# A change to a kernel

A Trainium2 kernel in raw Bass. Each change is traced through the code before it is run; then its result is given, and at the end why.

## The inputs

From the reference program:

~~~python
D_MODEL = 1024
BATCH = 1
SEQ = 1024
DEPTH = 1
DEC_BATCH = 1
DEC_SEQ = 32
PAST_LEN = 128
CHUNK = 64
Q_BLOCK = 128
RMS_EPS = 1e-6
NEG_INF = -1e30
MLA_HEADS = 8
QK_NOPE = 64
QK_ROPE = 32
QK_DIM = QK_NOPE + QK_ROPE
V_DIM = 64
Q_LORA = 256
KV_LORA = 128
ROPE_BASE = 10000.0
ATTN_SCALE = QK_DIM ** -0.5
RWKV_HEADS = 8
RWKV_HEAD = 64
RWKV_DIM = RWKV_HEADS * RWKV_HEAD
W_LORA = 64
A_LORA = 64
G_LORA = 128
LN_X_EPS = 64e-5
N_BRANCH = 2
BRANCH_DIM = 512
MLA_COLS = Q_LORA + KV_LORA + QK_ROPE
RWKV_COLS = 3 * RWKV_DIM + W_LORA + A_LORA + G_LORA
GATE_COLS = N_BRANCH * D_MODEL
IN_COLS = MLA_COLS + RWKV_COLS + GATE_COLS
N_GROUPS = 4
EXPERTS_PER_GROUP = 8
N_EXPERTS = N_GROUPS * EXPERTS_PER_GROUP
EXPERT_FF = 256
TOP_K = 2
MOE_BLOCK = 128
kernel_name = "hybrid_mla_rwkv7_hiermoe_stream_step"
~~~

The reference program's inputs, by name, type and shape:

~~~text
x_prompt: float32 [1, 1024, 1024]
x_sample: float32 [1, 32, 1024]
cache_kv_latent: float32 [1, 1, 128, 128]
cache_k_rope: float32 [1, 1, 128, 32]
state_wkv: float32 [1, 1, 8, 64, 64]
state_shift: float32 [1, 1, 1, 1792]
norm_mix_g: float32 [1, 1024]
w_in: float32 [1, 1024, 4256]
q_norm_g: float32 [1, 256]
w_uq: float32 [1, 256, 8, 96]
kv_norm_g: float32 [1, 128]
w_ukv: float32 [1, 128, 8, 128]
q_head_norm_g: float32 [1, 96]
k_head_norm_g: float32 [1, 96]
rwkv_mu: float32 [1, 1792]
rwkv_w0: float32 [1, 512]
rwkv_w2: float32 [1, 64, 512]
rwkv_a0: float32 [1, 512]
rwkv_a2: float32 [1, 64, 512]
rwkv_g2: float32 [1, 128, 512]
rwkv_k_k: float32 [1, 512]
rwkv_k_a: float32 [1, 512]
rwkv_r_k: float32 [1, 8, 64]
rwkv_lnx_g: float32 [1, 512]
rwkv_lnx_b: float32 [1, 512]
w_out: float32 [1, 2, 512, 1024]
norm_ffn_g: float32 [1, 1024]
w_router_group: float32 [1, 1024, 4]
b_router_group: float32 [1, 4]
w_router_expert: float32 [1, 1024, 4, 8]
b_router_expert: float32 [1, 4, 8]
w_expert_gate: float32 [1, 32, 1024, 256]
w_expert_up: float32 [1, 32, 1024, 256]
w_expert_down: float32 [1, 32, 256, 1024]
~~~

## The kernel

This version passes the check below. Parts that the changes do not touch are left out, as marked.

~~~python
import math
from contextlib import ExitStack
import concourse.bass as bass
from concourse import mybir
F32 = mybir.dt.float32
I32 = mybir.dt.int32
U32 = mybir.dt.uint32
ALU = mybir.AluOpType
ACT = mybir.ActivationFunctionType
AX = mybir.AxisListType.X
P = 128
D = 1024
DC = D // P
SEQ, DEC, PAST = 1024, 32, 128
NPT = SEQ // P
NT = NPT + 1
PAST_TILE = NT
EPS = 1e-6
H, NOPE, ROPE, VD = 8, 64, 32, 64
HALF = ROPE // 2
QK = NOPE + ROPE
QL, KL = 256, 128
MLA = QL + KL + ROPE
NEG = -1e30
HB = H // 2
RD, RH = 512, 64
ZC = 1792
ZT = ZC // P
W_LORA = 64
PAIRS = RD // P
# ... lines 31 to 39 left out
START = 1
class InOrder:
    def __init__(self, eng, sem):
        self.eng, self.sem, self.n = eng, sem, 0
    def __call__(self, ins):
        self.n += 1
        ins.then_inc(self.sem, 1)
        self.eng.wait_ge(self.sem, self.n)
    def lap(self):
        self.eng.sem_clear(self.sem)
# ... lines 50 to 54 left out
def goes_on(eng, sem):
    eng.sem_inc(sem, 1)
def prime(nc, sems):
    with nc.Block() as block:
        @block.sync
        def _(sp):
            for s in sems:
                sp.sem_inc(s, START)
def give_back(nc, sems):
    with nc.Block() as block:
        @block.sync
        def _(sp):
            for s in sems:
# ... lines 68 to 74 stand in the diff
        sems = []
        def sem(n):
            sems.append(c.enter_context(nc.semaphore("a_" + n)))
            return sems[-1]
        banks = [c.enter_context(nc.psum_tensor(f"a_ps{i}", [P, 512], F32)) for i in range(8)]
# ... lines 80 to 84 left out
        ident = sb("ident", [P, P])
# ... lines 86 to 88 left out
        g_head = sb("g_head", [P, 2, QK])
        mu = sb("mu", [P, ZT])
        shift_in = sb("shift_in", [P, ZT])
        trigs = sb("trigs", [P, NT + 1, ROPE])
# ... lines 93 to 99 stand in the diff
        zlast = sb("zlast", [P, 2, ZT])
        zm = sb("zm", [P, ZT, P])
# ... lines 102 to 114 left out
        (w_in, first_in, past_in, consts_in, ones_set, dve_step,
         x_squared, r_ms, r_root, r_ready, spread_done, h_ready, z_done, z_copied, zm_ready, row_kept,
         p1_done, p1_copied, lat_ss, lat_ms, lat_root, c_ready, cT_done, cT_copied, qkv_done, qkv_copied, head_ms, head_root,
         qk_ready, qkT_done, qkT_copied, lat_stored, v_stored, qk_stored, zm_stored, shift_stored) = (sem(n) for n in (
# ... lines 119 to 122 left out
        x_in, xT_in, h_stored = ([sem(f"{n}{j}") for j in range(2)] for n in ("x_in", "xT_in", "h_stored"))
# ... lines 124 to 128 left out
        PAST_T = -1
# ... lines 130 to 134 left out
        def _(sp):
            def load_x(t):
                if t >= 2:
                    sp.wait_ge(x_squared, t - 1)
# ... lines 139 to 143 left out
            def store_h(t):
                sp.wait_ge(h_ready, t + 1)
                sp.dma_start(io["hT_d"][t], hT[t % 2][:]).then_inc(h_stored[t % 2], 16)
# ... lines 147 to 150 left out
            def store_v(t):
                sp.wait_ge(qkv_copied, turn(t) + 1)
                sp.dma_start(io["v_d"][t if t >= 0 else PAST_TILE], v[:]).then_inc(v_stored, 16)
            def store_qk(t):
                sp.wait_ge(qkT_copied, turns_before(t + 1))
                if t != PAST_T:
                    sp.dma_start(io["qT_d"][t], qkT[:, 0:H, :]).then_inc(qk_stored, 16)
                sp.dma_start(io["kT_d"][t if t >= 0 else PAST_TILE], qkT[:, H:, :]).then_inc(qk_stored, 16)
# ... lines 159 to 164 stand in the diff
            load_x(0)
            load_xT(0)
            sp.dma_start(g_mix[:], io["norm_mix_g"]).then_inc(first_in, 16)
            sp.dma_start(wkv[:], io["w_ukv"]).then_inc(first_in, 16)
            for dst, src in ((wq[:], io["w_uq"]), (trigs[:], io["trig"].rearrange("t p n -> p t n")),
# ... lines 170 to 174 left out
                sp.dma_start(dst, src).then_inc(consts_in, 16)
# ... lines 176 to 185 left out
            for t in range(NT):
# ... lines 187 to 191 left out
                    load_xT(t + 3)
                if t >= 1:
# ... lines 194 to 199 stand in the diff
                sp.dma_start(io["shift"][g], zlast[:, g, :]).then_inc(shift_stored, 16)
            sp.wait_ge(h_stored[0], 16 * ((NT + 1) // 2))
            sp.wait_ge(h_stored[1], 16 * (NT // 2))
# ... lines 203 to 205 left out
            sp.wait_ge(zm_stored, 16 * NT)
            sp.wait_ge(shift_stored, 32)
        @block.gpsimd
        def _(pool):
# ... lines 210 to 212 left out
        def _(dve):
            step = InOrder(dve, dve_step)
            def root_mean(t):
                dve.wait_ge(x_squared, t + 1)
                dve.tensor_scalar(rs[:, t:t + 1], rs[:, t:t + 1], 1.0 / D, EPS, ALU.mult, ALU.add).then_inc(r_ms, 1)
# ... lines 218 to 301 left out
            dve.wait_ge(consts_in, 16 * 8)
# ... lines 303 to 316 left out
            shifted(NT - 1)
        @block.scalar
# ... lines 319 to 325 stand in the diff
            def copy_p1(t):
                act.wait_ge(p1_done, t + 1)
                act.wait_ge(c_ready, turn(t))
                act.activation(p1[:], banks[P1_BANK][:, 0:MLA], ACT.Copy).then_inc(p1_copied, 1)
                act.wait_ge(p1_copied, t + 1)
                act.activation(p1sq[:], p1[:, 0:QL], ACT.Square, accum_out=ms[:, 0:1]).then_inc(lat_ss, 1)
                act.wait_ge(lat_ss, 2 * t + 1)
                act.activation(p1sq[:, 0:KL], p1[:, QL:QL + KL], ACT.Square, accum_out=ms[:, 1:2]).then_inc(lat_ss, 1)
# ... lines 334 to 336 left out
            def copy_z(t, n):
# ... lines 338 to 341 left out
                act.activation(z[t % 2][:, g:g + k, 1:], banks[Z_BANKS[n % 2]][:, 0:k * P].rearrange("p (a b) -> p a b", a=k),
                               ACT.Copy).then_inc(z_copied, 1)
# ... lines 344 to 348 left out
            def copy_qkv(t):
# ... lines 350 to 353 left out
                for n in range(2):
                    heads = slice(HB * n, HB * n + HB)
# ... lines 356 to 365 left out
            def copy_turned(t):
                if t != PAST_T:
                    act.wait_ge(qk_stored, 16 + 32 * t)
                first = H if t == PAST_T else 0
# ... lines 370 to 398 left out
        def _(pe):
# ... lines 400 to 434 left out
            def heads(t):
# ... lines 436 to 445 left out
            def turn_heads(t):
                pe.wait_ge(qk_ready, turn(t) + 1)
                first = H if t == PAST_T else 0
# ... lines 449 to 461 left out
            for t in range(NT):
# ... lines 463 to 467 left out
                heads(t)
                project_z(t, 2)
                project_z(t, 3)
# ... lines 471 to 477 stand in the diff
    UNITS, UW = 4, 512
    ITEMS = UNITS * NT
    LAST = NT - 1
    levels_of = lambda t: NL if t < LAST else sum(w < DEC for w in LEVELS)
    there = lambda t: 0 <= t < NT
    with ExitStack() as c:
        sb = lambda n, s: c.enter_context(nc.sbuf_tensor("b_" + n, s, F32))
        sems = []
        def sem(n):
            sems.append(c.enter_context(nc.semaphore("b_" + n)))
            return sems[-1]
        solve = c.enter_context(nc.psum_tensor("b_solve", [P, 2, 512], F32))
        banks = {i: c.enter_context(nc.psum_tensor(f"b_ps{i}", [P, 512], F32)) for i in range(2, 8)}
        paired = lambda i: banks[i][:].rearrange("p (a b) -> p a b", a=PAIRS)
        NORMS, XD, WY, C0, C1, FILL = range(2, 8)
# ... lines 493 to 512 stand in the diff
        kn = sb("kn", [P, PAIRS, P])
# ... lines 514 to 522 left out
        art = [sb(f"art{j}", [P, PAIRS, 2 * P]) for j in range(2)]
# ... lines 524 to 526 left out
        tok = [sb(f"tok{j}", [P, 3, RD]) for j in range(2)]
# ... lines 528 to 530 left out
        T = sb("T", [P, H, HALF_T])
# ... lines 532 to 534 left out
        L = [sb(f"L{i}", [P, H, Q if i < 2 else HALF_T]) for i in range(4)]
        low_of = lambda i: L[i % 2] if i < TURNED else L[i - 2]
# ... lines 537 to 559 stand in the diff
        def after(eng, sem, n):
            if n > 0:
# ... lines 562 to 567 stand in the diff
        def _(sp):
            def load_hT(q):
                after(sp, logits_done, q - 1)
                sp.dma_start(hT[q % 2][:], io["hT_d"][tile_of(q)]).then_inc(hT_in[q % 2], 16)
            def load_wg(u):
                after(sp, logits_done, (u - 1) * NT)
                col = u % 2 * D + u // 2 * UW
                sp.dma_start(wg[u % 2][:], io["w_gates"][:, :, col:col + UW]).then_inc(wg_in[u % 2], 16)
            def load_zm(n):
                after(sp, bon_done, n - 1)
                after(sp, v_turned, n - 1)
# ... lines 579 to 594 stand in the diff
            q = 0
            for s in range(-1, NT + 1):
                if s >= 2:
                    sp.wait_ge(out_ready, s - 1)
                    sp.dma_start(io["ob_d"][s - 2], y[:]).then_inc(ob_stored, 16)
                for _ in range(4):
                    if q < min(ITEMS, 3 + 4 * (s + 1)):
                        store_logits(q)
                        if q + 2 < ITEMS:
                            load_hT(q + 2)
                        if tile_of(q) == LAST and unit_of(q) + 2 < UNITS:
                            load_wg(unit_of(q) + 2)
                        q += 1
# ... lines 608 to 613 stand in the diff
            sp.dma_start(io["ob_d"][LAST], y[:]).then_inc(ob_stored, 16)
            sp.wait_ge(state_out, 2)
            sp.dma_start(io["wkv"][1], grown[:]).then_inc(state_stored, 16)
# ... lines 617 to 623 stand in the diff
            pool.memset(bias[:, 1:2], -CENTRE)
            pool.memset(one[:], 1.0)
            pool.memset(L[2][:], 0.0)
            pool.memset(S[0][:], 0.0).then_inc(set_done, 1)
        @block.vector
        def _(dve):
            step = InOrder(dve, dve_step)
            dve.wait_ge(consts_in, 16 * CONSTS)
            dve.wait_ge(set_done, 1)
# ... lines 633 to 635 left out
            heads = lambda a: spread(a.unsqueeze(2), [P, H, RH])
            def keys_squared(n):
                dve.wait_ge(zm_in[n % 2], 16 * (n // 2 + 1))
                after(dve, bon_done, n)
                step(dve.tensor_tensor(kk[:], k_of(n), col(k_k, PAIRS), ALU.mult))
                dve.tensor_tensor(kn[:], kk[:], kk[:], ALU.mult).then_inc(kk_sq, 1)
            def sums(n):
                dve.wait_ge(lora_done, n + 1)
                dve.tensor_tensor(sig[:], paired(C0), col(w0, PAIRS), ALU.add).then_inc(w_sum, 1)
# ... lines 645 to 653 left out
            def keys(n):
# ... lines 655 to 746 left out
            def merge(t, i):
# ... lines 748 to 755 left out
                flat = lambda n: solve[:, :, n * P:n * P + P].rearrange("p b (j i) -> p b j i", i=w)
# ... lines 757 to 799 left out
        def _(act):
# ... lines 801 to 815 left out
            def decay(n):
# ... lines 817 to 821 left out
                rows = P if n < LAST else DEC
# ... lines 823 to 832 left out
            def rows(n):
# ... lines 834 to 837 left out
            def bonus_factors(n):
                act.wait_ge(bon_done, n + 1)
                after(act, bonus_ready, n - 1)
                act.activation(bon[n % 2][:], banks[NORMS][:, 0:H], ACT.Copy).then_inc(bon_copied, 1)
            def copy_x(t):
                act.wait_ge(x_done, t + 1)
                act.activation(X[:], banks[XD][:], ACT.Copy).then_inc(x_copied, 1)
            def copy_w(t):
                act.wait_ge(w_done, t + 1)
                act.activation(W[:], banks[WY][:], ACT.Copy).then_inc(w_copied, 1)
            def copy_lower(t):
                act.wait_ge(merged, NL * t + NL - 1)
# ... lines 850 to 852 left out
                act.activation(U_right[HALF_T:, h:, :], U[t % 2][HALF_T:, 0:h, :], ACT.Copy).then_inc(lower_copied, 1)
            def copy_y(t):
                act.wait_ge(y_done, t + 1)
                after(act, ob_stored, 16 * t)
                act.activation(y[:], banks[WY][:].rearrange("p (h d) -> p h d", h=H), ACT.Copy).then_inc(y_copied, 1)
            def root(t):
                act.wait_ge(var_ready, t + 1)
                act.activation(st[:, 1], st[:, 1], ACT.Sqrt).then_inc(var_root, 1)
            done = [0]
# ... lines 862 to 878 stand in the diff
                        if there(t):
                            copy_x(t)
                    copy_logits_upto(issued)
# ... lines 882 to 901 left out
                    if there(s) and s < LAST and k == 10:
                        copy_lower(s)
        @block.tensor
# ... lines 905 to 926 stand in the diff
                for p in range(PAIRS):
                    cols = slice(p * P, (p + 1) * P)
                    pe.matmul(banks[C0][:, cols], wa2[0:W_LORA, cols], la[0:W_LORA, :], start=True, stop=True)
                    pe.matmul(banks[C1][:, cols], wa2[W_LORA:, cols], zms[n % 2][W_LORA:, 12, :], start=True, stop=True)
                pe.wait_ge(kk_sq, n + 1)
# ... lines 932 to 934 left out
                mm.then_inc(lora_done, 1)
            def gate(n):
                pe.wait_ge(w_sum, n + 1)
                pe.matmul(banks[C0][:], sg[:], g2[:], start=True, stop=True).then_inc(gate_done, 1)
            def values(n):
# ... lines 940 to 942 left out
                mm.then_inc(v_turned, 1)
            def rows(n):
                pe.wait_ge(inverse_ready, n + 1)
                pe.wait_ge(gate_copied, n + 1)
                pe.wait_ge(a_sum, n + 1)
                for p in range(PAIRS):
                    cols = slice(p * P, (p + 1) * P)
# ... lines 950 to 952 left out
            def bonus_factors(n):
                pe.wait_ge(feats_ready, n + 1)
                pe.wait_ge(nn_ready, n + 1)
                for p in range(PAIRS):
                    mm = pe.matmul(banks[NORMS][:, 2 * p:2 * p + 2], rkk[:, p, :], same_head[:, 0:P:RH], start=True, stop=True)
                mm.then_inc(bon_done, 1)
            def products(n, p):
# ... lines 960 to 964 left out
                for j in range(2):
                    bank = banks[(C0, C1)[j]]
                    f = slice(RH * j, RH * j + RH)
                    pe.matmul(bank[:, 0:2 * P], bt[f, p, :], art[n % 2][f, p, :], start=True, stop=True)
                    mm = pe.matmul(bank[:, 2 * P:], kt[f, p, :], art[n % 2][f, p, :], start=True, stop=True)
                mm.then_inc(gram_done, 1)
            def right_side(t):
# ... lines 972 to 978 stand in the diff
                            mm = pe.matmul(banks[XD][q, cols], M[t % 2][:, h, 1, 0:P][:, q], tok[t % 2][:, 2, cols],
                                           start=False, stop=(h % 2 == 1))
                mm.then_inc(x_done, 1)
            def solved(t):
                pe.wait_ge(x_copied, t + 1)
                pe.wait_ge(merged, NL * t + levels_of(t))
                pe.wait_ge(U_ready, TURNED * (t + 1))
                after(pe, y_copied, t)
                for h in range(H):
                    cols = slice(h * RH, (h + 1) * RH)
                    mm = pe.matmul(banks[WY][0:HALF_T, cols], U[t % 2][0:HALF_T, h, :], X[0:HALF_T, cols], start=True, stop=True)
                if t < LAST:
                    pe.wait_ge(lower_copied, t + 1)
                    for h in range(H):
                        cols = slice(h * RH, (h + 1) * RH)
                        mm = pe.matmul(banks[WY][HALF_T:, cols], U_right[:, h, :], X[:, cols], start=True, stop=True)
                mm.then_inc(w_done, 1)
            def state(t):
                real = P if t < LAST else DEC
# ... lines 998 to 1011 stand in the diff
                            pe.matmul(banks[WY][q, cols], M[t % 2][:, h, 0, P:][:, q], W[:, cols], start=False, stop=False)
                        for q in HALVES:
                            mm = pe.matmul(banks[WY][q, cols], M[t % 2][:, h, 1, P:][:, q], tok[t % 2][:, 2, cols],
                                           start=False, stop=(h % 2 == 1))
                mm.then_inc(y_done, 1)
            def low(t, i):
                if i == 0:
                    pe.wait_ge(T_ready, t + 1)
                else:
                    pe.wait_ge(merged, NL * t + i)
# ... lines 1022 to 1050 left out
            for s in range(-1, NT + 1):
                t, n = s - 1, s + 1
                for k in range(2 * NL):
# ... lines 1054 to 1069 left out
                    if there(n):
# ... lines 1071 to 1076 left out
                        if k == 7:
                            rows(n)
                        if k == 8:
# ... lines 1080 to 1086 stand in the diff
        sems = []
        def sem(n):
            sems.append(c.enter_context(nc.semaphore("c_" + n)))
            return sems[-1]
        ps = lambda n, s: c.enter_context(nc.psum_tensor("c_" + n, s, F32))
        score = [ps(f"score{i}", [P, 2, 512]) for i in range(2)]
# ... lines 1093 to 1101 stand in the diff
        total = sb("total", [P, 2])
        inv = sb("inv", [P, 1])
        out = [sb(f"out{j}", [P, NT, VD]) for j in range(2)]
        (const_in, score_done, score_free, top_ready, exp_done, turn_done, turn_dve, turn_act, probs_free, pv_done, acc_copied,
# ... lines 1106 to 1112 stand in the diff
        block = c.enter_context(nc.Block())
        keys = [[(k, P) for k in range(i + 1)] for i in range(NPT)] + [[(PAST_TILE, P), (NPT, DEC)]]
        width = [sum(n for _, n in ks) for ks in keys]
# ... lines 1116 to 1124 stand in the diff
            body(ROUNDS - 1, 0)
# ... lines 1126 to 1136 stand in the diff
                    sp.dma_start(keep["wo"][:, part, :], io["w_out"][:, part, :]).then_inc(keep["branch_weights_in"], 16)
                    sp.wait_ge(acc_copied, ROUND * u + STEPS * (j + 1) + START)
                    sp.dma_start(io["oa_d"][:, :, bass.ds(u * 2 + j, 1), :].rearrange("t p o n -> p t (o n)"),
                                 out[j][:]).then_inc(out_stored[j], 16)
# ... lines 1141 to 1147 stand in the diff
                sp.dma_start(io["h2_d"][NT + g], nothing[:]).then_inc(no_rows_set, 16)
                sp.dma_start(io["out"][NT + g], nothing[:]).then_inc(no_rows_set, 16)
# ... lines 1150 to 1154 left out
        def _(pool):
            pool.memset(nothing[:], 0.0).then_inc(nothing_set, 1)
        @block.vector
        def _(dve):
            step = InOrder(dve, dve_step)
            def maximum(u, p):
                b, s = p % 2, tile_of(p)
                sc = score[b][:].rearrange("p a n -> p (a n)")
                dve.wait_ge(score_done, ROUND * u + p + 1 + START)
# ... lines 1164 to 1166 left out
            def body(u, ahead):
                step.lap()
                for p in range(ROUND):
# ... lines 1170 to 1176 left out
                    else:
                        step(dve.tensor_copy(probsT[:, 0, :], turned[0][:, 0:P]))
                        dve.tensor_copy(probsT[0:DEC, 1, :], turned[0][0:DEC, P:2 * P]).then_inc(turn_dve, 1)
                    if p + 2 < ROUND + ahead:
                        maximum(u, p + 2)
                    dve.wait_ge(exp_done, G + 1 + START)
# ... lines 1183 to 1189 stand in the diff
            maximum(0, 0)
            maximum(0, 1)
            rounds(dve, body)
        @block.scalar
        def _(act):
# ... lines 1195 to 1197 left out
            def exponential(u, p):
# ... lines 1199 to 1203 left out
                act.activation(probs[b][:, 0:width[s]], score[b][:].rearrange("p a n -> p (a n)")[:, 0:width[s]],
                               ACT.Exp, bias=top[:, b:b + 1], accum_out=total[:, b:b + 1]).then_inc(exp_done, 1)
                act.wait_ge(exp_done, G + 1 + START)
                act.sem_inc(score_free, 1)
            def body(u, ahead):
                for p in range(ROUND):
# ... lines 1210 to 1213 left out
                    if n > 4:
                        act.wait_ge(turn_done, 2 * G + 2 + START)
                        act.wait_ge(pv_done, G + START)
                        act.activation(probsT[:, 4:n, :], turned[1][:, 0:(n - 4) * P], ACT.Copy).then_inc(turn_act, 1)
            exponential(0, 0)
            rounds(act, body)
        @block.tensor
        def _(pe):
# ... lines 1222 to 1229 stand in the diff
                        m = min(512, width[s] - n)
                        mm = pe.matmul(score[b][:, n // 512, 0:m], qT[j][:, s, :], kT[j][:, n // P:(n + m) // P, :],
                                       start=True, stop=True)
                else:
                    pe.matmul(score[b][:, 0, 0:P], qT[j][:, s, :], kT[j][:, PAST_TILE, :], start=True, stop=True)
                    mm = pe.matmul(score[b][:, 0, P:P + DEC], qT[j][:, s, :], kT[j][:, NPT, 0:DEC], start=True, stop=True)
                mm.then_inc(score_done, 1)
            def body(u, ahead):
                for p in range(ROUND):
# ... lines 1239 to 1243 left out
                    if wide:
                        pe.wait_ge(turn_act, wide_before(u, p) + START)
# ... lines 1246 to 1264 left out
def merge(nc, io, keep):
    UNITS = 4
    with ExitStack() as c:
        sb = lambda n, s, d=F32: c.enter_context(nc.sbuf_tensor("d_" + n, s, d))
        sems = []
        def sem(n):
            sems.append(c.enter_context(nc.semaphore("d_" + n)))
            return sems[-1]
        banks = [c.enter_context(nc.psum_tensor(f"d_ps{i}", [P, 512], F32)) for i in range(8)]
# ... lines 1274 to 1276 left out
        ident = sb("ident", [P, P])
        before = sb("before", [P, P])
# ... lines 1279 to 1281 left out
        real = sb("real", [P, 1])
# ... lines 1283 to 1287 left out
        junk = sb("junk", [P, D])
# ... lines 1289 to 1319 left out
        def after(eng, sem, n):
            if n > 0:
                eng.wait_ge(sem, n)
        @block.sync
        def _(sp):
# ... lines 1325 to 1367 left out
        def _(pool):
# ... lines 1369 to 1372 left out
        def _(dve):
# ... lines 1374 to 1469 left out
        def _(act):
# ... lines 1471 to 1508 left out
        def _(pe):
# ... lines 1510 to 1562 left out
def slots(nc, io, keep):
    BLOCKS = NE + OVERFLOW + 2
    NBMAX = -(-(SEQ + DEC) // CAP)
    with ExitStack() as c:
        sb = lambda n, s, d=F32: c.enter_context(nc.sbuf_tensor("e_" + n, s, d))
        sems = []
        def sem(n):
            sems.append(c.enter_context(nc.semaphore("e_" + n)))
            return sems[-1]
# ... lines 1572 to 1592 left out
        consts_in, set_done, dve_step, ready = (sem(n) for n in ("consts_in", "set_done", "dve_step", "ready"))
# ... lines 1594 to 1597 left out
        def _(sp):
# ... lines 1599 to 1606 left out
        def _(pool):
# ... lines 1608 to 1617 left out
        def _(dve):
# ... lines 1619 to 1658 left out
def experts(nc, io, keep):
# ... lines 1660 to 1662 left out
    with ExitStack() as c:
        sb = lambda n, s, d=F32: c.enter_context(nc.sbuf_tensor("f_" + n, s, d))
        sems = []
        def sem(n):
            sems.append(c.enter_context(nc.semaphore("f_" + n)))
            return sems[-1]
        ps = lambda n: c.enter_context(nc.psum_tensor("f_" + n, [P, 512], F32))
        ident = sb("ident", [P, P])
# ... lines 1671 to 1686 left out
        const_in, slot_in, dve_step = sem("const_in"), sem("slot_in"), sem("dve_step")
# ... lines 1688 to 1775 left out
        def _(sp):
# ... lines 1777 to 1791 left out
        def _(pool):
# ... lines 1793 to 1815 left out
        def _(dve):
# ... lines 1817 to 1841 left out
        def _(act):
# ... lines 1843 to 1862 left out
        def _(pe):
# ... lines 1864 to 1880 left out
def layer(nc, io):
    with ExitStack() as c:
        sb = lambda n, s, d=F32: c.enter_context(nc.sbuf_tensor(n, s, d))
# ... lines 1884 to 1891 stand in the diff
            plan=sb("plan", [P, OVERFLOW + 1], I32),
            branch_weights_in=branch_weights_in,
# ... lines 1894 to 1900 stand in the diff
            wd=[sb(f"wd{j}", [P, 2, D]) for j in range(WB)],
            weights_in={f"{w}_in{j}": c.enter_context(nc.semaphore(f"{w}_in{j}")) for w in ("up", "down") for j in range(WB)},
# ... lines 1903 to 1906 left out
def lay_out(inputs):
# ... lines 1908 to 1920 left out
    cols = lambda a: np.ascontiguousarray(a.reshape(-1, P).T)
# ... lines 1922 to 1927 left out
    wkv0 = np.zeros((P, PAIRS, P), np.float32)
# ... lines 1929 to 1940 left out
    return dict(
# ... lines 1942 to 1948 left out
        wa2=np.concatenate([i["rwkv_w2"][0], i["rwkv_a2"][0]], axis=0), g2=i["rwkv_g2"][0],
        vecs=np.ascontiguousarray(np.concatenate([cols(i[n][0]) for n in (
            "rwkv_mu", "rwkv_w0", "rwkv_a0", "rwkv_k_k", "rwkv_k_a", "rwkv_r_k")], axis=1)),
        rwkv_lnx_g=i["rwkv_lnx_g"][0], rwkv_lnx_b=i["rwkv_lnx_b"][0],
        same_head=(f // RH == r // RH).astype(np.float32),
        causal=np.concatenate([r < f, r <= f], axis=1).astype(np.float32),
        first=np.stack([(r == f + 1) & (f % 2 == 0), (f == r + 1) & (r % 2 == 0)], axis=1).astype(np.float32),
        merge_mask=np.ascontiguousarray(levels.transpose(1, 0, 2)),
        w_gates=chunks(np.ascontiguousarray(w_in[:, MLA + ZC:])), w_out=chunks(i["w_out"][0].reshape(2 * RD, D)),
# ... lines 1958 to 1961 left out
        real=(r < DEC).astype(np.float32), fixed=fixed,
# ... lines 1963 to 1971 left out
def kernel(**inputs):
# ... lines 1973 to 1977 left out
    io = {n: nc.dram_tensor(n, a.shape, mybir.dt.from_np(a.dtype), kind="ExternalInput").ap() for n, a in arrays.items()}
    for n, s in OUTPUTS.items():
        io[n] = nc.dram_tensor(n, s, F32, kind="ExternalOutput").ap()
    for n, s in SCRATCH.items():
        io[n] = nc.dram_tensor(n, s, F32, kind="Internal").ap()
# ... lines 1983 to 1985 left out
    rows = {n: np.asarray(got[n])[0:NT].reshape(NT * P, -1) for n in ("out", "lat", "kpe")}
    prompt, sample = slice(0, SEQ), slice(SEQ, SEQ + DEC)
    def state(g):
        s = np.asarray(got["wkv"])[g]
        heads = [s[RH * (h % 2):RH * (h % 2) + RH, h // 2, RH * (h % 2):RH * (h % 2) + RH].T for h in range(H)]
# ... lines 1991 to 1993 left out
    for g, part in enumerate((prompt, sample)):
        out.append((rows["lat"][part][None, None], rows["kpe"][part][None, None], state(g), shift(g)))
    return (rows["out"][prompt][None], rows["out"][sample][None], *out[0], *out[1])
~~~

## The check

Each version is built for the chip and then run in the instruction-level simulator with its race detector on. The run must end, and the outputs must be finite and agree with the reference within bounds. A version can fail by a data race, a semaphore race, a deadlock, NaN or inf, wrong values, a read of memory that it has not written, or a refusal by the build. The simulator fills memory that was never written with NaN and refuses most reads of bytes that still belong to an earlier tile.

## Change 1, to the kernel above

~~~diff
--- before.py
+++ after.py
@@ -68,7 +68,13 @@
                 sp.sem_clear(s)
 def spread(ap, shape):
     return ap.broadcast_to(shape)
-def inputs_stage(nc, io):
+def mixing_consts(early, io):
+    n = early["consts"]
+    return ((n["wa2"][:], io["wa2"]), (n["g2"][:], io["g2"]), (n["ident"][:], io["ident"]), (n["vecs"][:], io["vecs"]),
+            (n["ln"][:, 0, :], io["rwkv_lnx_g"].partition_broadcast(P)), (n["ln"][:, 1, :], io["rwkv_lnx_b"].partition_broadcast(P)),
+            (n["same_head"][:], io["same_head"]), (n["causal"][:], io["causal"]), (n["first"][:], io["first"]),
+            (n["merge_mask"][:], io["merge_mask"]), (n["state_given"][:], io["wkv0"]))
+def inputs_stage(nc, io, early):
     HK = H * QK // 2
     with ExitStack() as c:
         sb = lambda n, s: c.enter_context(nc.sbuf_tensor("a_" + n, s, F32))
@@ -93,7 +99,6 @@
         x = [sb(f"x{j}", [P, D]) for j in range(2)]
         xT = [sb(f"xT{j}", [P, DC, P]) for j in range(2)]
         hT = [sb(f"hT{j}", [P, DC, P]) for j in range(2)]
-        junk = sb("junk", [P, D])
         rs = sb("rs", [P, NT])
         diag = sb("diag", [P, P])
         z = [sb(f"z{j}", [P, ZT, P + 1]) for j in range(2)]
@@ -159,6 +164,15 @@
             def store_zm(t):
                 sp.wait_ge(zm_ready, t + 1)
                 sp.dma_start(io["zm_d"][t], zm[:]).then_inc(zm_stored, 16)
+            def load_for_mixing():
+                sp.wait_ge(h_stored[0], 16)
+                sp.wait_ge(h_stored[1], 16)
+                sp.wait_ge(zm_stored, 16)
+                for dst, src in mixing_consts(early, io):
+                    sp.dma_start(dst, src).then_inc(early["consts_in"], 16)
+                sp.dma_start(early["zm"][0], io["zm_d"][0]).then_inc(early["zm_in0"], 16)
+                sp.dma_start(early["hT"][0][:], io["hT_d"][0]).then_inc(early["hT_in0"], 16)
+                sp.dma_start(early["wg"][0][:], io["w_gates"][:, :, 0:512]).then_inc(early["wg_in0"], 16)
             sp.dma_start(ident[:], io["ident"]).then_inc(first_in, 16)
             sp.dma_start(cn[:, QL:], io["past_lat"]).then_inc(past_in, 16)
             sp.dma_start(kpe[:], io["past_kpe"]).then_inc(past_in, 16)
@@ -194,6 +208,8 @@
                     store_zm(t - 1)
                 store_v(t)
                 store_qk(t)
+                if t == NT - 3:
+                    load_for_mixing()
             store_zm(NT - 1)
             for g in range(2):
                 sp.wait_ge(row_kept, g + 1)
@@ -319,7 +335,7 @@
         def _(act):
             def square(t):
                 act.wait_ge(x_in[t % 2], 16 * (t // 2 + 1))
-                act.activation(junk[:], x[t % 2][:], ACT.Square, accum_out=rs[:, t:t + 1]).then_inc(x_squared, 1)
+                act.activation(x[t % 2][:], x[t % 2][:], ACT.Square, accum_out=rs[:, t:t + 1]).then_inc(x_squared, 1)
             def root(t):
                 act.wait_ge(r_ms, t + 1)
                 act.activation(rs[:, t:t + 1], rs[:, t:t + 1], ACT.Sqrt).then_inc(r_root, 1)
@@ -471,7 +487,7 @@
                 if t + 1 < NT:
                     project(t + 1)
                 turn_heads(t)
-def mixing(nc, io):
+def mixing(nc, io, early):
     LEVELS = (2, 4, 8, 16, 32, 64)
     NL = len(LEVELS)
     TURNED = sum(2 * w <= 32 for w in LEVELS)
@@ -493,20 +509,13 @@
         HALVES = (slice(0, P // 2), slice(P // 2, P))
         HALF_T, Q = P // 2, P // 4
         slot_of = lambda h, g: h if g == 0 else (h + H // 2) % H
-        wa2 = sb("wa2", [P, RD])
-        g2 = sb("g2", [P, RD])
-        ident = sb("ident", [P, P])
-        vecs = sb("vecs", [P, ZT + 5 * PAIRS])
+        wa2, g2, ident, vecs, ln, same_head, causal, first, merge_mask, state_given = (early["consts"][n] for n in (
+            "wa2 g2 ident vecs ln same_head causal first merge_mask state_given").split())
         w0, a0, k_k, k_a, r_k = (vecs[:, ZT + PAIRS * n:ZT + PAIRS * (n + 1)] for n in range(5))
-        ln = sb("ln", [P, 2, RD])
-        same_head = sb("same_head", [P, P])
-        causal = sb("causal", [P, 2 * P])
-        first = sb("first", [P, 2, P])
-        merge_mask = sb("merge_mask", [P, NL - 1, Q])
-        wg = [sb(f"wg{j}", [P, DC, UW]) for j in range(2)]
-        hT = [sb(f"hT{j}", [P, DC, P]) for j in range(2)]
+        wg = [early["wg"][0], sb("wg1", [P, DC, UW])]
+        hT = [early["hT"][0], sb("hT1", [P, DC, P])]
         logits = [sb(f"logits{j}", [P, UW]) for j in range(2)]
-        zms = [sb(f"zm{j}", [P, ZT, P]) for j in range(2)]
+        zms = early["zm"]
         la = sb("la", [P, P])
         sg = sb("sg", [P, P])
         kk = sb("kk", [P, PAIRS, P])
@@ -537,23 +546,24 @@
         X = sb("X", [P, RD])
         W = sb("W", [P, RD])
         S = [sb(f"S{j}", [P, PAIRS, P]) for j in range(2)]
-        state_given = sb("state_given", [P, PAIRS, P])
         grown = sb("grown", [P, PAIRS, P])
         y = sb("y", [P, H, RH])
         normed = sb("normed", [P, RD])
         bonus = sb("bonus", [P, RD])
         st = sb("st", [P, 2, H])
-        (consts_in, set_done, lora_in, kk_sq, lora_done, gate_done, gate_copied, w_sum, w_sig, a_sum, a_sig, nn_ready, nn_root,
+        (set_done, lora_in, kk_sq, lora_done, gate_done, gate_copied, w_sum, w_sig, a_sum, a_sig, nn_ready, nn_root,
          cs_ready, e_ready, inverse_ready, feats_ready, v_turned, v_copied, rows_done, rows_copied, bon_done, bon_copied, wc_ready,
          gram_done, gram_copied, T_ready, U_ready, low_done, low_copied, merge_done, merged, x_done, x_copied, w_done, w_copied,
          y_done, y_copied, d_done, s_ready, var_ready, var_root, out_ready, ob_stored, state_out, state_stored,
-         logits_done, logits_copied, bonus_ready, lower_copied, U_begun, dve_step) = (sem(n) for n in (
-             "consts_in set_done lora_in kk_sq lora_done gate_done gate_copied w_sum w_sig a_sum a_sig nn_ready nn_root "
+         logits_done, logits_copied, bonus_ready, lower_copied, U_begun, no_logits, dve_step) = (sem(n) for n in (
+             "set_done lora_in kk_sq lora_done gate_done gate_copied w_sum w_sig a_sum a_sig nn_ready nn_root "
              "cs_ready e_ready inverse_ready feats_ready v_turned v_copied rows_done rows_copied bon_done bon_copied wc_ready "
              "gram_done gram_copied T_ready U_ready low_done low_copied merge_done merged x_done x_copied w_done w_copied "
              "y_done y_copied d_done s_ready var_ready var_root out_ready ob_stored state_out state_stored "
-             "logits_done logits_copied bonus_ready lower_copied U_begun dve_step").split())
-        zm_in, hT_in, wg_in, logits_stored = ([sem(f"{n}{j}") for j in range(2)] for n in ("zm_in", "hT_in", "wg_in", "logits_stored"))
+             "logits_done logits_copied bonus_ready lower_copied U_begun no_logits dve_step").split())
+        logits_stored = [sem("logits_stored0"), sem("logits_stored1")]
+        zm_in, hT_in, wg_in = ([early[f"{n}0"], sem(f"{n}1")] for n in ("zm_in", "hT_in", "wg_in"))
+        consts_in = early["consts_in"]
         c.callback(give_back, nc, sems)
         block = c.enter_context(nc.Block())
         CONSTS = 11
@@ -562,6 +572,11 @@
                 eng.wait_ge(sem, n)
         unit_of, tile_of = lambda q: q // NT, lambda q: q % NT
         FILL_OF = (3, 2, 3, 3, 3, 2, 4, 4, 2, 1, 2, 3)
+        QUADS = [slice(DEC * n, DEC * n + DEC) for n in range(P // DEC)]
+        FOLDED = UW // len(QUADS)
+        parts_of = lambda q: DC if tile_of(q) < LAST else 2
+        parts_upto = lambda q: (q // NT * NT - q // NT + q % NT) * DC + q // NT * 2
+        stores_upto = lambda q: 16 * sum(1 if tile_of(i) < LAST else len(QUADS) for i in range(q % 2, q, 2))
         def fill_of(s, k):
             return 2 if s < 0 else FILL_OF[k]
         @block.sync
@@ -579,16 +594,14 @@
                 sp.dma_start(zms[n % 2][:], io["zm_d"][n]).then_inc(zm_in[n % 2], 16)
             def store_logits(q):
                 sp.wait_ge(logits_copied, q + 1)
-                sp.dma_start(io["gate_d"][tile_of(q), :, unit_of(q), :], logits[q % 2][:]).then_inc(logits_stored[q % 2], 16)
-            load_zm(0)
-            for dst, src in ((wa2[:], io["wa2"]), (g2[:], io["g2"]), (ident[:], io["ident"]),
-                             (vecs[:], io["vecs"]), (ln[:, 0, :], io["rwkv_lnx_g"].partition_broadcast(P)),
-                             (ln[:, 1, :], io["rwkv_lnx_b"].partition_broadcast(P)), (same_head[:], io["same_head"]),
-                             (causal[:], io["causal"]), (first[:], io["first"]), (merge_mask[:], io["merge_mask"]),
-                             (state_given[:], io["wkv0"])):
-                sp.dma_start(dst, src).then_inc(consts_in, 16)
-            load_hT(0)
-            load_wg(0)
+                if tile_of(q) < LAST:
+                    sp.dma_start(io["gate_d"][tile_of(q), :, unit_of(q), :], logits[q % 2][:]).then_inc(logits_stored[q % 2], 16)
+                    return
+                for n, rows in enumerate(QUADS):
+                    sp.dma_start(io["gate_d"][LAST, 0:DEC, unit_of(q), n * FOLDED:(n + 1) * FOLDED],
+                                 logits[q % 2][rows, 0:FOLDED]).then_inc(logits_stored[q % 2], 16)
+            for n in range(2):
+                sp.dma_start(io["gate_d"][LAST, DEC:, 2 * n:2 * n + 2, :], io["x"][LAST, DEC:, :].rearrange("p (a b) -> p a b", a=2)).then_inc(no_logits, 16)
             load_hT(1)
             load_zm(1)
             load_wg(1)
@@ -608,6 +621,9 @@
                 if s + 3 < NT:
                     load_zm(s + 3)
                 if s == LAST:
+                    sp.wait_ge(bon_done, NT)
+                    sp.wait_ge(v_turned, NT)
+                    load_head(sp, io, early, 0, 0, early["head_in0"])
                     sp.wait_ge(state_out, 1)
                     sp.dma_start(io["wkv"][0], grown[:]).then_inc(state_stored, 16)
             sp.wait_ge(out_ready, NT)
@@ -617,7 +633,8 @@
             sp.wait_ge(state_stored, 32)
             sp.wait_ge(ob_stored, 16 * NT)
             for j in range(2):
-                sp.wait_ge(logits_stored[j], 16 * (ITEMS // 2))
+                sp.wait_ge(logits_stored[j], stores_upto(ITEMS + j))
+            sp.wait_ge(no_logits, 32)
         @block.gpsimd
         def _(pool):
             pool.memset(bias[:, 0:1], CENTRE)
@@ -862,17 +879,18 @@
             def copy_logits():
                 q = done[0]
                 act.wait_ge(logits_done, q + 1)
-                after(act, logits_stored[q % 2], 16 * (q // 2))
-                act.activation(logits[q % 2][:], banks[FILL][:], ACT.Copy).then_inc(logits_copied, 1)
+                after(act, logits_stored[q % 2], stores_upto(q))
+                n = UW if tile_of(q) < LAST else FOLDED
+                act.activation(logits[q % 2][:, 0:n], banks[FILL][:, 0:n], ACT.Copy).then_inc(logits_copied, 1)
                 done[0] += 1
             def copy_logits_upto(matmuls):
-                while done[0] < ITEMS and DC * (done[0] + 1) <= matmuls:
+                while done[0] < ITEMS and parts_upto(done[0] + 1) <= matmuls:
                     copy_logits()
             issued = 0
             for s in range(-1, NT + 1):
                 t, n = s - 1, s + 1
                 for k in range(2 * NL):
-                    issued = min(DC * ITEMS, issued + fill_of(s, k))
+                    issued = min(parts_upto(ITEMS), issued + fill_of(s, k))
                     if k == 0:
                         if there(n):
                             lora(n)
@@ -905,22 +923,28 @@
         def _(pe):
             pe.wait_ge(consts_in, 16 * CONSTS)
             pe.wait_ge(set_done, 1)
-            filled = [0]
+            filled = [0, 0]
             def fill(count):
                 for _ in range(count):
-                    q, k = filled[0] // DC, filled[0] % DC
+                    q, part = filled
                     if q == ITEMS:
                         return
                     u = unit_of(q)
-                    if k == 0:
+                    if part == 0:
                         pe.wait_ge(hT_in[q % 2], 16 * (q // 2 + 1))
                         if tile_of(q) == 0:
                             pe.wait_ge(wg_in[u % 2], 16 * (u // 2 + 1))
                         after(pe, logits_copied, q)
-                    mm = pe.matmul(banks[FILL][:], hT[q % 2][:, k, :], wg[u % 2][:, k, :], start=(k == 0), stop=(k == DC - 1))
-                    if k == DC - 1:
+                    for k in range(DC * part // parts_of(q), DC * (part + 1) // parts_of(q)):
+                        if tile_of(q) < LAST:
+                            mm = pe.matmul(banks[FILL][:], hT[q % 2][:, k, :], wg[u % 2][:, k, :], start=(k == 0), stop=(k == DC - 1))
+                            continue
+                        for n, rows in enumerate(QUADS):
+                            mm = pe.matmul(banks[FILL][rows, 0:FOLDED], hT[q % 2][:, k, 0:DEC], wg[u % 2][:, k, n * FOLDED:(n + 1) * FOLDED],
+                                           start=(k == 0), stop=(k == DC - 1), tile_position=(0, DEC * n))
+                    filled[:] = (q, part + 1) if part + 1 < parts_of(q) else (q + 1, 0)
+                    if filled[1] == 0:
                         mm.then_inc(logits_done, 1)
-                    filled[0] += 1
             def lora(n):
                 pe.wait_ge(lora_in, n + 1)
                 after(pe, gram_copied, PAIRS * n)
@@ -972,7 +996,8 @@
                 after(pe, s_ready, t)
                 pe.wait_ge(v_copied, min(t + 2, NT))
                 for p in range(PAIRS):
-                    pe.matmul(banks[XD][:, p * P:(p + 1) * P], art[t % 2][:, p, 0:P], S[t % 2][:, p, :], start=True, stop=False)
+                    for q in HALVES:
+                        pe.matmul(banks[XD][q, p * P:(p + 1) * P], art[t % 2][:, p, 0:P][:, q], S[t % 2][:, p, :], start=True, stop=False)
                     for h in (2 * p, 2 * p + 1):
                         cols = slice(h * RH, (h + 1) * RH)
                         for q in HALVES:
@@ -998,14 +1023,17 @@
                 pe.wait_ge(w_copied, t + 1)
                 pe.wait_ge(rows_copied, t + 1)
                 for p in range(PAIRS):
-                    cols = slice(p * P, (p + 1) * P)
-                    pe.matmul(banks[XD][:, cols], tok[t % 2][0:real, 1, cols], W[0:real, cols], start=True, stop=False)
-                    mm = pe.matmul(banks[XD][:, cols], tok[t % 2][0:real, 0, cols], tok[t % 2][0:real, 2, cols],
-                                   start=False, stop=True)
+                    heads = [(q, slice((2 * p + j) * RH, (2 * p + j + 1) * RH)) for j, q in enumerate(HALVES)]
+                    for q, cols in heads:
+                        pe.matmul(banks[XD][q, cols], tok[t % 2][0:real, 1, cols], W[0:real, cols], start=True, stop=False)
+                    for q, cols in heads:
+                        mm = pe.matmul(banks[XD][q, cols], tok[t % 2][0:real, 0, cols], tok[t % 2][0:real, 2, cols],
+                                       start=False, stop=True)
                 mm.then_inc(d_done, 1)
             def outputs(t):
                 for p in range(PAIRS):
-                    pe.matmul(banks[WY][:, p * P:(p + 1) * P], art[t % 2][:, p, P:], S[t % 2][:, p, :], start=True, stop=False)
+                    for q in HALVES:
+                        pe.matmul(banks[WY][q, p * P:(p + 1) * P], art[t % 2][:, p, P:][:, q], S[t % 2][:, p, :], start=True, stop=False)
                     for h in (2 * p, 2 * p + 1):
                         cols = slice(h * RH, (h + 1) * RH)
                         for q in HALVES:
@@ -1080,7 +1108,12 @@
                             bonus_factors(n)
                         if k >= 8:
                             products(n, k - 8)
-def attention(nc, io, keep):
+def load_head(sp, io, early, h, j, sem):
+    head = lambda x: x[:, :, bass.ds(h, 1), :]
+    sp.dma_start(early["qT"][j], head(io["qT_d"][0:NT]).rearrange("t d o n -> d t (o n)")).then_inc(sem, 16)
+    sp.dma_start(early["kT"][j], head(io["kT_d"]).rearrange("t d o n -> d t (o n)")).then_inc(sem, 16)
+    sp.dma_start(early["v"][j], head(io["v_d"]).rearrange("t p o n -> p t (o n)")).then_inc(sem, 16)
+def attention(nc, io, keep, early):
     STEPS = NT
     with ExitStack() as c:
         sb = lambda n, s: c.enter_context(nc.sbuf_tensor("c_" + n, s, F32))
@@ -1093,9 +1126,8 @@
         turned = [ps(f"turned{i}", [P, 512]) for i in range(2)]
         acc = ps("acc", [P, 512])
         ident = sb("ident", [P, P])
-        qT = [sb(f"qT{j}", [QK, NT, P]) for j in range(2)]
-        kT = [sb(f"kT{j}", [QK, NT + 1, P]) for j in range(2)]
-        v = [sb(f"v{j}", [P, NT + 1, VD]) for j in range(2)]
+        qT, kT, v = early["qT"], early["kT"], early["v"]
+        qT[1], kT[1], v[1] = sb("qT1", [QK, NT, P])[:], sb("kT1", [QK, NT + 1, P])[:], sb("v1", [P, NT + 1, VD])[:]
         probs = [sb(f"probs{i}", [P, NPT * P]) for i in range(2)]
         probsT = sb("probsT", [P, NPT, P])
         top = sb("top", [P, 2])
@@ -1106,7 +1138,8 @@
          total_free, nothing_set, no_rows_set, dve_step) = (sem(n) for n in (
              "const_in score_done score_free top_ready exp_done turn_done turn_dve turn_act probs_free pv_done acc_copied "
              "total_free nothing_set no_rows_set dve_step").split())
-        head_in = [sem("head_in0"), sem("head_in1")]
+        head_in = [early["head_in0"], sem("head_in1")]
+        HEAD_START = (0, START)
         out_stored = [sem("out_stored0"), sem("out_stored1")]
         nothing = sb("nothing", [P, D])
         prime(nc, [s for s in sems if not s.name.endswith("_step")])
@@ -1116,9 +1149,10 @@
         ROUND = 2 * STEPS
         ROUNDS = H // 2
         head_of = lambda p: p // STEPS % 2
-        tile_of = lambda p: p % STEPS
+        TILE_ORDER = (NPT - 1, 0, NPT - 2, 1, NPT - 3, 2, NPT - 4, NPT, 3)
+        tile_of = lambda p: TILE_ORDER[p % STEPS]
         WIDE = sum(len(ks) > 4 for ks in keys)
-        wide_before = lambda u, p: 2 * WIDE * u + WIDE * (p // STEPS) + sum(len(keys[n]) > 4 for n in range(tile_of(p)))
+        wide_before = lambda u, p: 2 * WIDE * u + WIDE * (p // STEPS) + sum(len(keys[TILE_ORDER[n]]) > 4 for n in range(p % STEPS))
         def rounds(eng, body):
             with eng.Fori(0, ROUNDS - 1) as u:
                 body(u, ROUND)
@@ -1126,11 +1160,7 @@
         @block.sync
         def _(sp):
             def load(u, j):
-                h = u * 2 + j
-                head = lambda x: x[:, :, bass.ds(h, 1), :]
-                sp.dma_start(qT[j][:], head(io["qT_d"][0:NT]).rearrange("t d o n -> d t (o n)")).then_inc(head_in[j], 16)
-                sp.dma_start(kT[j][:], head(io["kT_d"]).rearrange("t d o n -> d t (o n)")).then_inc(head_in[j], 16)
-                sp.dma_start(v[j][:], head(io["v_d"]).rearrange("t p o n -> p t (o n)")).then_inc(head_in[j], 16)
+                load_head(sp, io, early, u * 2 + j, j, head_in[j])
             def body(u, ahead):
                 for j in range(2):
                     part = bass.ds(u * 2 + j, 1)
@@ -1141,7 +1171,6 @@
                     if ahead:
                         load(u + 1, j)
             sp.dma_start(ident[:], io["ident"]).then_inc(const_in, 16)
-            load(0, 0)
             load(0, 1)
             sp.wait_ge(nothing_set, 1 + START)
             for g in range(NG):
@@ -1183,7 +1212,7 @@
                     dve.wait_ge(acc_copied, G + START)
                     step(dve.reciprocal(inv[:], total[:, b:b + 1]))
                     dve.sem_inc(total_free, 1)
-                    if s == 0:
+                    if p % STEPS == 0:
                         dve.wait_ge(out_stored[j], 16 * u + START)
                     dve.wait_ge(pv_done, G + 1 + START)
                     dve.tensor_scalar(out[j][:, s, :], acc[:, 0:VD], inv[:, 0:1], None, ALU.mult).then_inc(acc_copied, 1)
@@ -1222,8 +1251,8 @@
             pe.wait_ge(const_in, 16 + START)
             def scores(u, p):
                 b, s, j = p % 2, tile_of(p), head_of(p)
-                if s == 0:
-                    pe.wait_ge(head_in[j], 48 * (u + p // ROUND + 1) + START)
+                if p % STEPS == 0:
+                    pe.wait_ge(head_in[j], 48 * (u + p // ROUND + 1) + HEAD_START[j])
                 pe.wait_ge(score_free, ROUND * u + p + 1 + START)
                 if s < NPT:
                     for n in range(0, width[s], 512):
@@ -1884,8 +1913,26 @@
         gathered = {n: c.enter_context(nc.semaphore(n)) for n in (
             "table_set", "scattered", "x_in0", "x_in1", "x_in2", "x_in3", "o_x_in0", "added0", "added1", "o_added")}
         branch_weights_in = c.enter_context(nc.semaphore("branch_weights_in"))
-        inputs_stage(nc, io)
-        mixing(nc, io)
+        upto_attention = c.enter_context(ExitStack())
+        upto_mixing = c.enter_context(ExitStack())
+        right = lambda s, n, shape: s.enter_context(nc.sbuf_tensor("r_" + n, shape, F32, side="right"))
+        zm = right(upto_attention, "zm", [P, 2, ZT * P])
+        flat = zm[:].rearrange("p a b -> p (a b)")
+        view = lambda rows, a, k: flat[0:rows, a:a + k[0] * k[1]].rearrange("p (x y) -> p x y", y=k[1])
+        early = dict(
+            zm=[zm[:, j].rearrange("p (a b) -> p a b", b=P) for j in range(2)],
+            qT=[view(QK, 0, (NT, P)), None], kT=[view(QK, NT * P, (NT + 1, P)), None],
+            v=[view(P, (2 * NT + 1) * P, (NT + 1, VD)), None],
+            wg=[right(upto_mixing, "wg0", [P, DC, 512])],
+            hT=[right(upto_mixing, "hT0", [P, DC, P])],
+            consts={n: right(upto_mixing, n, [P] + s) for n, s in (
+                ("wa2", [RD]), ("g2", [RD]), ("ident", [P]), ("vecs", [ZT + 5 * PAIRS]), ("ln", [2, RD]), ("same_head", [P]),
+                ("causal", [2 * P]), ("first", [2, P]), ("merge_mask", [5, P // 4]), ("state_given", [PAIRS, P]))},
+            **{n: c.enter_context(nc.semaphore("r_" + n)) for n in ("consts_in", "zm_in0", "hT_in0", "wg_in0", "head_in0")},
+        )
+        inputs_stage(nc, io, early)
+        mixing(nc, io, early)
+        upto_mixing.close()
         keep = dict(
             run=sb("run", [P, NE]),
             route=sb("route", [P, NT, 2 * NE + 6]),
@@ -1894,7 +1941,8 @@
         )
         with ExitStack() as upto_merge:
             keep["wo"] = upto_merge.enter_context(nc.sbuf_tensor("wo", [P, 2 * HB, D], F32))
-            attention(nc, io, keep)
+            attention(nc, io, keep, early)
+            upto_attention.close()
             merge(nc, io, keep)
         keep.update(
             wgu=[sb(f"wgu{j}", [P, DC, 2 * FF]) for j in range(WB)],
~~~

### Trace

1. Hunks in order.
- `mixing_consts`: eleven (buffer, input) pairs. `inputs_stage` takes `early`.
- `junk` is removed, and `square` writes `x[t % 2]` in place.
- `load_for_mixing` runs at t = NT-3 = 6 on SP: constants, zm 0, hT 0, wg 0.
- `mixing` takes constants, `wg[0]`, `hT[0]` and `zms` from `early`; four semaphores become early ones; `no_logits` is new.
- Fill is counted in parts, with the last tile folded over four quadrants: bank FILL, `logits`, `gate_d`, `logits_stored`.
- SP at s == LAST issues `load_head` into the zm bytes.
- `right_side`, `state` and `outputs` split their matmuls by partition halves: banks XD and WY.
- `attention`: early head buffers, `HEAD_START`, `TILE_ORDER`, `wide_before`, two `p % STEPS == 0` tests.
- `layer`: right-side buffers and two ExitStacks.

2. In-place square. Could the next load overwrite x early? `load_x(t)` waits `x_squared` at t-1, which is the square of tile t-2, the last user of that slot. The projection has its own `xT`. Each square waits `x_in`. No printed reader needs the old x. Closed.

3. Early loads. Can `h_stored[0] >= 16` be met by a store other than tile 0's? `hT` has two slots, so store 2 needs `h_ready` for tile 2, whose write into slot 0 must follow store 0; that wait is in left-out lines. `zm` has one slot and the same shape. The DRAM reads of `hT_d[0]` and `zm_d[0]` therefore follow full counts. The Trainium skill's DMA page says only the full increment means landed, and each wait here is a full one.

4. Counts on early semaphores. `mixing_consts` lists wa2, g2, ident, vecs, two ln rows, same_head, causal, first, merge_mask, state_given: 11, so 176 = `16 * CONSTS`. zm_in0, hT_in0 and wg_in0 each get one 16 for the removed load, matching `16 * (n // 2 + 1)` at n = 0. They are not in the stage `sems`, so `give_back` does not clear them while a DMA is in flight.

5. Space. Right side: zm 14336 B, wg0 16384, hT0 4096, constants 2048+2048+512+136+4096+512+1024+1024+640+2048 = 14088; in all 48904 B per partition, alive during `inputs_stage`, less the 4096 of `junk`. That stage's total cannot be formed, since its weight tiles are left out. The stack order on the right is zm first, then the rest; `upto_mixing` closes before `upto_attention`, so it is last in, first out.

6. Folded last tile. For q = 8: parts 0 and 1 cover k 0..3 and 4..7. Each k issues four matmuls, lhsT [128, 32], rhs [128, 128], output partitions 32n..32n+31, columns 0:128, position (0, 32n). Could `start` of one quadrant clear another's sum? The skill's PSUM page states the cleared region is bank × the quadrants written, so the four groups are independent, and different column tiles may share a bank. ACT copies [128, 0:128], all written. SP stores quadrant n to columns n*128.. of rows 0:32. Rows 32: come from `x` through two DMAs per `no_logits`, waited at 32; the four units are covered by 2n:2n+2. These are finite filler on rows that hold no token.

7. Store counts. `stores_upto(q)` sums earlier same-parity items: for q = 10, items 0,2,4,6 give 16 each and item 8 gives 64, total 128, which is what SP will have issued. At the end, range(0,36,2) and range(1,37,2) cover all 36 items. Closed.

8. Part counts. `parts_upto(9)` = 8*8+2 = 66; `parts_upto(36)` = 264. The fill budget is 24 + 32 per s, so 280 by s = 7. ACT's `issued` follows the same increments and never waits for an item that PE has not filled.

9. Does PE now run ahead of SP's loads into a deadlock? At s = 5 PE reaches 216 parts; items 0..26 take 198, so 27 and 28 finish and item 29 starts at part 214, in k = 11. SP at s = 5 handles q < 27 and loads hT through 28. Item 29 needs `store_logits(27)` in SP's s = 6, behind `out_ready >= 5`, tile 4. PE works on t = 4 in s = 5. The same occurs at s = 6 for item 33. SP's `load_zm(8)` at the end of s = 5 needs `bon_done` 7, issued at or before k = 8 or so of s = 5. Thus the question is whether tile 4's outputs and DVE's normalising precede that k = 11 fill; `copy_x(t)` is early in the step, but the exact places are left out. No cycle follows from the printed lines. With two gained slots (g = 2) the begun item is already loaded.

10. XD and WY splits. In `right_side`, both halves start for pair p before its additions, and pair p+1 starts after them; a start on partitions 64: leaves quadrants 0 and 1 alone. The clear of earlier columns' bits removes no data. `outputs` is the same. Each product's rows and K are unchanged.

11. `state` writes only the diagonal 64×64 blocks. What is in the others? Bank XD was written over all rows and columns by `right_side(t)`, so they hold finite old values. The full product also had non-zero cross-head blocks, so the reader had to mask or skip them already. The second matmul adds after both starts, on the bits its own half set. Values hold.

12. `load_head` over zm. Layout: qT 0..1151, kT 1152..2431, v 2432..3071, within 3584. SP waits `bon_done` and `v_turned` at NT, the same two counts that free a slot in `load_zm`, here for both slots. Tile 8's features are done by PE in s = 7, so SP at s = 8 does not hang. `qT_d` and its peers were stored in the earlier stage. 48 lands on `head_in0`.

13. Attention. head_in0 is unprimed, and `HEAD_START[0]` = 0, so u = 0 waits 48; p = 18 gives 96 after the reload. Head 1 keeps START. SP reloads a head after `acc_copied` counts nine steps, whatever their order. `TILE_ORDER` (7,0,6,1,5,2,4,8,3) is a permutation of 0..8. Wide tiles are 4..7: positions 0, 2, 4, 6; `wide_before` at position 3 gives 2, matching ACT's copies. The first step of each head waits `out_stored`.

14. Weighing. No certain fault appeared. The riskiest new access is `load_head` over the zm bytes, closed by `sp.wait_ge(bon_done, NT)` with `sp.wait_ge(v_turned, NT)`. What remains open is the step 9 run-ahead and the space in `inputs_stage`, both resting on left-out lines. The forecast is that it passes.

Verdict before the run: it passes the check (chance of passing: 77 in 100).

### Result

The version deadlocked.

~~~text
DeadlockException: Deadlock detected!
simulate(): machine quiescent with 11 timeline(s) still parked — deadlock:
  Core 0: PE waits for SP, SP waits for DVE, DVE waits for PE.
  The program has branches, so an instruction said to be still to come may never run.
  Core 0: PE is stuck at I-7431 (EventSemaphore, just before kernel.py:940): b_hT_in1 (Sem217) is 224 and must be >= 240. SP I-3062 (DMACopy, kernel.py:586) would add 16, but comes 2 instructions after I-3058, where SP is stuck; 3 more instructions would add to it.
  Core 0: SP is stuck at I-3058 (DMACopy, kernel.py:612): b_out_ready (Sem203) is 4 and must be >= 5. DVE I-4005 (TensorTensor, kernel.py:754) would add 1, but comes 20 instructions after I-3972, where DVE is stuck; 4 more instructions would add to it.
  Core 0: DVE is stuck at I-3972 (TensorTensor, kernel.py:695): b_gram_done (Sem185) is 27 and must be >= 28. PE I-7438 (Matmult, kernel.py:993) would add 1, but comes 6 instructions after I-7431, where PE is stuck; 8 more instru
~~~

## Trying a fix

Step 9 found it: PE's 240 on `b_hT_in1` is item 29, begun at part 214 in s = 5; SP needs `b_out_ready` 5 before that load; DVE needs `b_gram_done` 28, behind PE's fill. SP's bound must count parts; k = 11 should cross no item boundary.

~~~diff
--- before.py
+++ after.py
@@ -572,5 +572,5 @@
                 eng.wait_ge(sem, n)
         unit_of, tile_of = lambda q: q // NT, lambda q: q % NT
-        FILL_OF = (3, 2, 3, 3, 3, 2, 4, 4, 2, 1, 2, 3)
+        FILL_OF = (3, 2, 3, 3, 3, 2, 4, 4, 2, 2, 2, 2)
         QUADS = [slice(DEC * n, DEC * n + DEC) for n in range(P // DEC)]
         FOLDED = UW // len(QUADS)
@@ -606,17 +606,17 @@
             load_zm(1)
             load_wg(1)
-            q = 0
+            q = issued = 0
             for s in range(-1, NT + 1):
+                issued = min(parts_upto(ITEMS), issued + sum(fill_of(s, k) for k in range(2 * NL)))
                 if s >= 2:
                     sp.wait_ge(out_ready, s - 1)
                     sp.dma_start(io["ob_d"][s - 2], y[:]).then_inc(ob_stored, 16)
-                for _ in range(4):
-                    if q < min(ITEMS, 3 + 4 * (s + 1)):
-                        store_logits(q)
-                        if q + 2 < ITEMS:
-                            load_hT(q + 2)
-                        if tile_of(q) == LAST and unit_of(q) + 2 < UNITS:
-                            load_wg(unit_of(q) + 2)
-                        q += 1
+                while q < ITEMS and parts_upto(q + 1) <= issued:
+                    store_logits(q)
+                    if q + 2 < ITEMS:
+                        load_hT(q + 2)
+                    if tile_of(q) == LAST and unit_of(q) + 2 < UNITS:
+                        load_wg(unit_of(q) + 2)
+                    q += 1
                 if s + 3 < NT:
                     load_zm(s + 3)
~~~

SP now handles 29 items through s = 5 and 33 through s = 6, so items 29 and 33 are loaded without the next `out_ready`. Each step still fills 32 parts, but items 28 and 32 now end at k = 10, away from the k = 11 fill. ACT uses the same counts and no space changes. The remaining risk is a fault in the folded tile, the early head load or attention that the deadlock hid. Chance of passing: 82 in 100.

The patched version passed the check.

The run confirms that the deadlock is gone and that nothing it hid fails the check; the patched version was not run on a chip. The patch cures the fault and gives up no part of the change. The `FILL_OF` edit moves one part from k = 11 to k = 9. No printed line calls for "k = 11 should cross no item boundary", and no run tested that edit alone.

## Why change 1 failed

The rule is that a load placed behind a wait in one step must not be needed by work that the wait's signal follows. SP's quota `if q < min(ITEMS, 3 + 4 * (s + 1))` is 24 + 32(s + 1) parts divided by 8. While every item cost `DC` parts, each step ended on an item boundary and SP had stored every finished item and loaded two ahead. `parts_of` broke that equality. Unsatisfiable semaphore waits are a cause of hangs that the Trainium skill's page on debugging hangs gives, so a chip would stop as well (not run).

The trace in hindsight. Step 9 went wrong. It found the exact place and then set it aside with "No cycle follows from the printed lines". Its last sentence, that with two gained slots "the begun item is already loaded", is true: item 24 at s = 4 is one past the quota of 23. It gives no cover at s = 5, where three short items lie behind and the quota of 27 lets `load_hT(q + 2)` reach only item 28.

The step asked whether tile 4's normalising precedes the fill at k = 11, left that open because the lines are left out, and the trace still forecast a pass. The printed quota was enough for alarm, since the change altered the parts per item and left that line as it was. Step 8 is true but covers ACT's pace against PE's; SP's pace is the one that fails. Step 11 takes the cross-head blocks to be masked by a reader that it never examined.

To carry over. When a change alters how much work an item takes in a paced pipeline, recompute every other engine's quota that was derived from the old pace: for each step compare the last item begun with the last item loaded, and check whether the missing load sits behind a wait on that same step.
